# A change to a kernel

A Trainium2 kernel in Tile. Each change is traced through the code before it is run; then its result is given, and at the end why.

## The inputs

From the reference program:

~~~python
D_MODEL = 1024
BATCH = 1
SEQ = 256
DEPTH = 2
GRID_W = 64
CTX_LEN = 256
EPS = 1e-6
DEEPNORM_ALPHA = (2 * DEPTH) ** 0.25
DEEPNORM_BETA = (8 * DEPTH) ** -0.25
RET_HEADS = 8
RET_DK = 64
RET_DV = 128
RET_CHUNK = 128
RET_W = RET_HEADS * RET_DV
ATT_HEADS = 16
ATT_KV_HEADS = 4
ATT_DH = 64
ATT_W = ATT_HEADS * ATT_DH
Q_BLOCK = 128
ROPE_THETA = 10000.0
CONV_CH = 1024
CONV_K = 31
N_EXPERTS = 64
TOP_K = 8
N_GROUPS = 8
TOPK_GROUPS = 4
D_EXPERT = 256
D_SHARED = 256
ROUTED_SCALE = 2.5
MOE_BLOCK = 128
N_BRANCHES = 3
SPLIT_SIZES = (RET_HEADS * RET_DK, RET_HEADS * RET_DK, RET_W, RET_W,
               ATT_W, ATT_KV_HEADS * ATT_DH, ATT_KV_HEADS * ATT_DH,
               2 * CONV_CH, N_BRANCHES * D_MODEL)
D_IN = sum(SPLIT_SIZES)
kernel_name = 'hybrid_dit_retention_gqa_conformer_moe'
~~~

The reference program's inputs, by name, type and shape:

~~~text
x: float32 [1, 256, 1024]
c: float32 [1, 1024]
ctx: float32 [1, 256, 1024]
c_ctx: float32 [1024]
w_ada: float32 [2, 1024, 6144]
b_ada: float32 [2, 6144]
w_in: float32 [2, 1024, 9728]
ret_decay_logit: float32 [2, 2, 8]
att_q_norm: float32 [2, 64]
att_k_norm: float32 [2, 64]
conv_dw: float32 [2, 31, 1024]
conv_db: float32 [2, 1024]
conv_ln_g: float32 [2, 1024]
conv_ln_b: float32 [2, 1024]
w_ret_o: float32 [2, 1024, 1024]
w_att_o: float32 [2, 1024, 1024]
w_conv_o: float32 [2, 1024, 1024]
w_out: float32 [2, 1024, 1024]
ln1_g: float32 [2, 1024]
ln1_b: float32 [2, 1024]
w_router: float32 [2, 1024, 64]
router_bias: float32 [2, 64]
w_exp_gate: float32 [2, 64, 1024, 256]
w_exp_up: float32 [2, 64, 1024, 256]
w_exp_down: float32 [2, 64, 256, 1024]
w_sh_gate: float32 [2, 1024, 256]
w_sh_up: float32 [2, 1024, 256]
w_sh_down: float32 [2, 256, 1024]
ln2_g: float32 [2, 1024]
ln2_b: float32 [2, 1024]
~~~

## The kernel

This version passes the check below. Parts that the changes do not touch are left out, as marked.

~~~python
import numpy as np
from contextlib import ExitStack, contextmanager, nullcontext
import concourse.bass as bass
import concourse.tile as tile
from concourse import mybir
from concourse.bass import ds
from concourse.hw_specs import get_activation_tables
F32 = mybir.dt.float32
FR = mybir.dt.float32r
BF = mybir.dt.bfloat16
I32 = mybir.dt.int32
AF = mybir.ActivationFunctionType
OP = mybir.AluOpType
AX = mybir.AxisListType
PSUM = bass.MemoryType.PSUM
DRAM = bass.MemoryType.DRAM
D = 1024
T = 256
L = 2
EPS = 1e-6
ALPHA = (2 * L) ** 0.25
NE = 64
BIG = 3.0e38
# ... lines 24 to 33 stand in the diff
            88, 88, 88, 80, 76, 64, 64, 64, 64, 64, 64, 64, 64, 64, 64, 60, 60, 56, 56, 56, 48, 48, 48, 48, 48, 44, 44,
            44, 44, 40, 40, 36, 36, 36, 32, 32, 32, 28, 28, 28, 20],
        1: [144, 124, 112, 108, 104, 100, 88, 88, 84, 80, 76, 76, 64, 64, 64, 60, 60, 56, 52, 52, 52, 48, 44, 44, 40, 40, 40,
            40, 40, 40, 36, 36, 36, 36, 36, 32, 32, 32, 28, 28, 28, 28, 28, 24, 24, 24, 24, 20, 20, 20, 20, 20, 20, 16,
            16, 16, 16, 16, 16, 12, 12, 12, 12, 8]}
def spread(caps):
    kind = [(c > 64) + (c > 128) for c in caps]
    return sorted(range(NE), key=lambda s: ((kind[:s].count(kind[s]) + 0.5) / kind.count(kind[s]), s))
def blocks(cap):
    return [cap] if cap <= 128 else [128, cap - 128]
_C = {}
_off = 0
for _n, _w in (("ident", 128), ("iota", 128), ("iota64", 128), ("tok", 4),
               ("eid", 1), ("caps0", 64), ("caps1", 64), ("cos", 64), ("sin", 64),
               ("delta", 512), ("sel", 2), ("dummy", 1)):
# ... lines 49 to 52 left out
def body(ctx, tc, A, out, dbg=None):
    nc = tc.nc
    pe, act, dve, pool, sp = nc.tensor, nc.scalar, nc.vector, nc.gpsimd, nc.sync
    def mkpool(name, bufs, space=None):
        kw = {} if space is None else {"space": space}
        return ctx.enter_context(tc.tile_pool(name=name, bufs=bufs, **kw))
# ... lines 59 to 63 left out
        if dbg is not None and name in dbg:
            sp.dma_start(dbg[name], ap)
    nchunk = [0]
    def hilo(hi, lo, src, eng=dve):
        act.activation(hi, src, AF.Copy)
        eng.tensor_tensor(lo, src, hi, op=OP.subtract)
    WP, turns = [], {"raw": 0, "parts": 0}
    share = [0]
    @contextmanager
    def split_on_pool(every):
        share.append(share[0])
        share[0] = every
        yield
        share[0] = share.pop()
    @contextmanager
    def weight_pool(name, raw, parts, own=False):
        with tc.tile_pool(name=name, bufs=1, reuse_waits="tile") as p:
            WP.append(dict(pool=p, raw=raw, parts=parts, own=own))
# ... lines 82 to 88 stand in the diff
            if i < w[kind]:
                return w["pool"], w[kind]
            i -= w[kind]
    def load(ap):
        p, n = buffer("raw")
        w = p.tile([128, 2048], F32, name="raw", tag="raw", bufs=n)
        sp.dma_start(w, ap)
        return w
    def piece(w, j, nk):
        p, n = buffer("parts")
# ... lines 99 to 101 left out
        return tuple(z.rearrange("p (k n) -> p k n", k=nk) for z in (hi, lo))
# ... lines 103 to 107 left out
    def w_ada(l, j):
        return A["w_ada"][l * 24 + j]
    cv = consts.tile([128, 8, 2], F32, name="cv")
    sp.dma_start(cv, A["cond"].rearrange("p (k n) -> p k n", k=8))
    FIRST = (0, 4, 1, 5, 2, 6, 3, 7)
    ctx.enter_context(weight_pool("weights", 2, 3))
    start = ctx.enter_context(ExitStack())
    start.enter_context(weight_pool("w_start", 4, 0))
    first = [load(w_ada(0, j)) for j in FIRST[:3]]
    cst = consts.tile([128, NCONST], F32, name="cst")
    sp.dma_start(cst, A["consts"])
    def C(n, p=128):
        o, w = _C[n]
        return cst[:p, o:o + w]
    ident = C("ident")
    mean_d = consts.tile([128, 128], F32, name="mean_d")
    dve.memset(mean_d, 1.0 / D)
# ... lines 125 to 129 left out
    dve.tensor_scalar(upper_b, C("iota"), C("eid"), None, op0=OP.is_gt)
    eps = consts.tile([128, 1], F32, name="eps")
    dve.memset(eps, EPS)
    cosT = C("cos").rearrange("p (t f) -> p t f", t=2)
    sinT = C("sin").rearrange("p (t f) -> p t f", t=2)
    def bank(tag="mm", bufs=4):
        return ps.tile([128, 512], F32, name=tag, tag=tag, bufs=bufs)
    def mm(o, a, b, start, stop):
        ops = []
        for x, y in zip(a, b):
            ops += [(x[0], y[0]), (x[0], y[1])]
            if len(x) == 2:
                ops.append((x[1], y[0]))
        for i, (l_, r_) in enumerate(ops):
            pe.matmul(o, l_, r_, start=start and i == 0, stop=stop and i == len(ops) - 1)
    def rsqrt_small(P, o, var, n):
        v, a = (P.tile(list(o.shape), F32, name=z, tag="rs_" + z, bufs=2) for z in ("v", "a"))
        dve.tensor_scalar(v, var, n, EPS, op0=OP.mult, op1=OP.add)
        dve.tensor_scalar(o.bitcast(I32), v.bitcast(I32), 1, None, op0=OP.logical_shift_right)
        dve.tensor_scalar(o.bitcast(I32), o.bitcast(I32), -1.0, 1597463007.0, op0=OP.mult, op1=OP.add)
        for _ in range(3):
# ... lines 151 to 162 left out
    modrow = dr.tile([L, 2, 6 * D], F32, name="modrow")
# ... lines 164 to 166 left out
    sp.dma_start(lnT, A["lnT"].rearrange("p (i k) -> p i k", k=8))
    hb = consts.tile([128, 16, 512], FR, name="hb")
    def ada(l, chunks, loaded=()):
        def modulation(j, r):
            m = j // 4
            if m in MODT:
                q = bank("aux", 2)
                for i in range(2):
                    pe.matmul(q[:, 2 * i:2 * i + 2], r[:, i * 128:i * 128 + 128], C("sel", 5), start=True, stop=True)
                k0 = 2 * (j % 4)
                dve.tensor_scalar(modT[:, l, MODT[m], k0:k0 + 2], q[:, :4].rearrange("p (a b) -> p a b", a=2),
                                  1.0 if m in (1, 4) else 0.0, None, op0=OP.add)
            if m > 1:
                q = bank("aux", 2)
                pe.matmul(q[:2, :256], C("sel", 5), r, start=True, stop=True)
                s = wk.tile([2, 256], F32, name="adasum", tag="adasum")
                dve.tensor_scalar(s, q[:2, :256], 1.0 if m == 4 else 0.0, None, op0=OP.add)
                sp.dma_start(modrow[l, :, j * 256:j * 256 + 256], s)
        last = None
        for i, j in enumerate(chunks):
            w = slab(loaded[i] if i < len(loaded) else w_ada(l, j))
            p = bank()
            for k in range(8):
                wh, wl = (z[:, k % 4] for z in w[k // 4])
                pe.matmul(p[:4, :256], cv2[:, k], wh, start=k == 0, stop=False)
                pe.matmul(p[:2, :256], cv2[:, k, 0:2], wl, start=False, stop=k == 7)
            r = wk.tile([5, 256], F32, name="adarow", tag="adarow", bufs=4)
            sp.dma_start(r[4:5], A["b_ada"][l:l + 1, j * 256:j * 256 + 256])
            act.activation(r[0:4], p[:4, :256], AF.Copy)
            if last:
                modulation(*last)
            last = j, r
        modulation(*last)
    def bcast(P, ap, name, bufs=1):
        t = P.tile([128, D], F32, name=name, tag=name, bufs=bufs)
        sp.dma_start(t, ap.to_broadcast([128, D]))
        return t
    def mod_b(P, l, m, who, bufs=1):
        return bcast(P, modrow[l, who:who + 1, m * D:(m + 1) * D], f"mod{m}", bufs)
    lg = consts.tile([128, L * 16], F32, name="lg")
    sp.dma_start(lg, A["decay"].to_broadcast([128, L * 16]))
# ... lines 208 to 221 left out
    lgx = consts.tile([128, 3, L * 8], F32, name="lgx")
    lg4 = lg.rearrange("p (l w h) -> p l w h", l=L, w=2)
    lgo = lgx.rearrange("p i (l h) -> p i l h", l=L)
    dve.tensor_scalar(lgo[:, 0], lg4[:, :, 1], -1.0, None, op0=OP.mult)
    dve.tensor_scalar(lgo[:, 1], lg4[:, :, 0], 256.0, None, op0=OP.mult)
    dve.tensor_scalar(lgo[:, 2], lg4[:, :, 1], 256.0, None, op0=OP.mult)
    h2d = dr.tile([512, D], F32, name="h2d")
    yd = dr.tile([512 + 128, D], F32, name="yd")
    gd = dr.tile([2, 8, 128, 512], F32, name="gd")
    xd = dr.tile([512, D], F32, name="xd")
# ... lines 232 to 239 stand in the diff
        dve.tensor_tensor(f[:, 0], modT[:, l, m + 1], g, op=OP.mult)
        dve.tensor_tensor(f[:, 1], modT[:, l, m + 1], b, op=OP.mult)
        dve.tensor_tensor(f[:, 1], f[:, 1], modT[:, l, m], op=OP.add)
        return f[:, 0], f[:, 1]
    def enter(x, w, mod, hi, lo):
        for c in range(2):
            p = bank("tr", 2)
            h_ = actt("h_")
            for k in range(4):
                ks = slice(k * 128, k * 128 + 128)
                pe.transpose(p[:, ks], x[:, c * 512 + k * 128:c * 512 + k * 128 + 128], ident)
            for k in range(4):
                ks = slice(k * 128, k * 128 + 128)
                f, b = (z[:, 4 * c + k, w:w + 1] for z in mod)
                if k % 2:
                    dve.tensor_scalar(h_[:, ks], p[:, ks], f, b, op0=OP.mult, op1=OP.add)
                else:
                    act.activation(h_[:, ks], p[:, ks], AF.Identity, bias=b, scale=f)
            hilo(hi[:, 4 * c:4 * c + 4], lo[:, 4 * c:4 * c + 4], h_.rearrange("p (k n) -> p k n", k=4))
# ... lines 259 to 261 left out
    def row(name):
        return wk.tile([128, D], F32, name=name, tag="row", bufs=4)
    h4 = lambda z: z.rearrange("p a (h e) -> p a h e", e=64)
    def rope(P, o, src):
        nh = src.shape[2]
        c_ = cosT[:, :, None, :].to_broadcast([128, 2, nh, 32])
        s__ = sinT[:, :, None, :].to_broadcast([128, 2, nh, 32])
        x1, x2 = src[:, :, :, 0:32], src[:, :, :, 32:64]
        for o_, y1, y2, op in ((o[:, :, :, 0:32], c_, s__, OP.subtract), (o[:, :, :, 32:64], s__, c_, OP.add)):
# ... lines 271 to 274 left out
    def mix(l):
        hT = [(hb[:, k], hb[:, 8 + k]) for k in range(8)]
        NQ = 512 if l == 0 else T
        NT = NQ // 128
        NS = NQ // T
        B2 = 1 if l == 0 else 2
        def wi(s):
            return slab(A["w_in"][l * 38 + s])
        def wo(i, s):
            return slab(A["w_o"][(l * 4 + i) * 4 + s])
        def projT(w, n):
            o = [bank(), bank()]
            for h in range(2):
                for c in range(2):
                    mm(o[c][:, :n], [tuple(z[:, k, c * 128:c * 128 + 128] for z in w[h]) for k in range(4)],
                       [tuple(z[:, :n] for z in hT[4 * h + k]) for k in range(4)], h == 0, h == 1)
            return o
        def proj(w, src, nt):
            o = [bank().rearrange("p (a b) -> p a b", a=2) for _ in range(nt // 2)]
            for t in range(nt):
                for h in range(2):
                    mm(o[t // 2][:, t % 2], [tuple(z[:, t * 128:t * 128 + 128] for z in src[4 * h + k]) for k in range(4)],
                       [tuple(z[:, k] for z in w[h]) for k in range(4)], h == 0, h == 1)
            return o
        merged, early = [], set()
        with pool_of(f"mix{l}") as M:
            def newT():
                return [tuple(M.tile([128, NQ], FR, name="bT", tag="bT", bufs=16) for _ in range(2)) for _ in range(8)]
            def gates(br, s, ahead=False):
                gate = projT(wi(S_GT + br * 4 + s), NQ)
                sg = []
                for i in range(2):
                    sg.append(actt("sg")[:, :NQ])
                    act.activation(sg[i], gate[i][:, :NQ], AF.Copy if ahead else AF.Sigmoid)
# ... lines 309 to 312 left out
            def merge(br, bT):
              with split_on_pool(SHARE["merge"][l]):
                for s in range(4):
                    if (br, s) in early:
                        sg = []
                        for i in range(2):
                            sg.append(actt("sg")[:, :NQ])
# ... lines 320 to 324 left out
                    b = [bank(), bank()]
                    for h in range(2):
                        for c in range(2):
                            mm(b[c][:, :NQ], [tuple(z[:, k, c * 128:c * 128 + 128] for z in w[h]) for k in range(4)],
                               [bT[4 * h + k] for k in range(4)], h == 0, h == 1)
                    for i in range(2):
                        if len(merged) < 8:
                            if i == 0:
                                mg = row("mg")
                            m = mg[:, i * NQ:i * NQ + NQ]
                            dve.tensor_tensor(m, b[i][:, :NQ], sg[i], op=OP.mult)
                            merged.append(m)
# ... lines 337 to 340 left out
            with pool_of(f"conv{l}") as PC:
                conv_tile, conv_norm, conv_out = conv(l, PC, NQ, NS, lambda t: projT(wi(S_CU + t), NQ), newT)
                with pool_of(f"ret{l}") as P, split_on_pool(SHARE["ret"][l]):
# ... lines 344 to 351 left out
                    merge(0, bT)
                conv_norm()
                merge(2, conv_out(newT()))
            with pool_of(f"att{l}") as P, split_on_pool(SHARE["att"][l]):
                bT = newT()
                for p in attention(l, P, NQ, NS, NT, B2, lambda s, nt: proj(wi(s), hT, nt), bT):
                    ada(l, range(8 + 4 * p, 12 + 4 * p))
                    if p in EARLY[1]:
                        gates(1, p, True)
                merge(1, bT)
        return merged
    def norm(x_):
# ... lines 364 to 369 left out
        dve.tensor_scalar(y.bitcast(I32), v.bitcast(I32), 1, None, op0=OP.logical_shift_right)
        dve.tensor_scalar(y.bitcast(I32), y.bitcast(I32), -1.0, 1597463007.0, op0=OP.mult, op1=OP.add)
# ... lines 372 to 375 left out
        dve.tensor_scalar(x_, x_, mv[:, 0:1], y, op0=OP.subtract, op1=OP.mult)
    def conv(l, P, NQ, NS, proj_t, newT):
        cpk = P.tile([128, 8, 34], F32, name="cpk")
        sp.dma_start(cpk, A["conv"][l].rearrange("p (t n) -> p t n", t=8))
        v = lambda z: z.rearrange("p (s n) -> p s n", s=NS)
        ys = []
        def conv_tile(t):
# ... lines 383 to 395 left out
            ys.append(y)
        def conv_norm():
            mean_p = bank("aux", 2)
            for t in range(8):
                pe.matmul(mean_p[:, :NQ], mean_d, ys[t], start=t == 0, stop=t == 7)
            var_p = bank("aux", 2)
            for t in range(8):
                dve.tensor_tensor(ys[t], ys[t], mean_p[:, :NQ], op=OP.subtract)
# ... lines 404 to 417 left out
    def retention(l, P, NQ, NS, NT, B2, proj_r, proj_t, bT):
        delta = C("delta").rearrange("p (j i) -> p j i", j=2)
        def two(name, dt=F32):
            return P.tile([128, 2, T], dt, name=name, tag=name, bufs=2)
        def decays(head):
            gf, gb = lg[:, l * 16 + head:l * 16 + head + 1], lg[:, l * 16 + 8 + head:l * 16 + 9 + head]
# ... lines 424 to 438 left out
        for half in range(2):
            qT, kT = [], []
            for s0, nt, dst in ((S_RQ, NT, qT), (S_RK, 4, kT)):
                bs = proj_r(s0 + half, nt)
                z = row("z").rearrange("p (t n) -> p t n", t=4)
                rope(P, h4(z[:, 0:2]), h4(bs[0]))
                if nt == 4:
                    act.activation(z[:, 2:4], bs[1], AF.Copy)
                for pr in range(2):
                    p = bank("tr", 2)
# ... lines 449 to 453 left out
                    dst.append((hi, lo))
            for pr in range(2):
                vb = proj_r(S_RV + half * 2 + pr, 4)
                vh, vl = (wk.tile([128, 4, 256], FR, name=n, tag="row", bufs=4) for n in ("vh", "vl"))
# ... lines 458 to 461 left out
                for hh in range(2):
                    rgs.append(P.tile([128, NQ], F32, name="rg", tag="rg", bufs=2))
                    act.activation(rgs[hh], gt[hh][:, :NQ], AF.Silu)
                ln_exp_set()
                for hh in range(2):
                    head = half * 4 + pr * 2 + hh
                    ml, mx = masks.pop(head)
                    if head < 7:
                        masks[head + 1] = decays(head + 1)
                    o = 64 * hh
                    yp = bank()
                    for w in range(NS):
                        qs = slice(w * T, w * T + T)
                        pairs = [(0, ml), (1, mx)] if w == 0 else [(1, ml)]
                        for ip, (kp, mk) in enumerate(pairs):
                            s_p = bank("tr", 2)
                            for j in range(2):
                                js = slice(kp * T + j * 128, kp * T + j * 128 + 128)
                                mm(s_p[:, j * T:j * T + T], [tuple(z[o:o + 64, js] for z in kT[pr])],
                                   [tuple(z[o:o + 64, qs] for z in qT[pr])], True, True)
# ... lines 482 to 485 left out
                            vs = slice(hh * 128, hh * 128 + 128)
# ... lines 487 to 489 left out
                    act.activation(y, yp[:, :NQ], AF.Copy)
                    mp = bank("aux", 2)
                    pe.matmul(mp[:, :NQ], mean_e, y, start=True, stop=True)
                    dve.tensor_tensor(y, y, mp[:, :NQ], op=OP.subtract)
                    sq = actt("sq")[:, :NQ]
                    act.activation(sq, y, AF.Square)
                    vp = bank("aux", 2)
# ... lines 497 to 500 left out
                    dve.tensor_tensor(y, y, rgs[hh], op=OP.mult)
                    hilo(bT[head][0], bT[head][1], y)
                yield half * 2 + pr
    def attention(l, P, NQ, NS, NT, B2, proj_r, bT):
        nrm = P.tile([128, 2, 64], F32, name="nrm")
        sp.dma_start(nrm.rearrange("p a e -> p (a e)"), A["qk_norm"][l:l + 1].to_broadcast([128, 128]))
        dve.tensor_scalar(nrm[:, 0], nrm[:, 0], 0.125, None, op0=OP.mult)
        def heads(s, nt, which):
# ... lines 509 to 513 left out
            for i, b in enumerate(bs):
# ... lines 515 to 518 left out
            for i, (b, o) in enumerate(zip(bs, (zn, z[:, 2:4]))):
                o = h4(o)
                dve.tensor_tensor(o, b, rr[:, i, :, :, None].to_broadcast([128, 2, 4, 64]), op=OP.mult)
                pool.tensor_tensor(o, o, nrm[:, which, None, None, :].to_broadcast([128, 2, 4, 64]), op=OP.mult)
            rope(P, h4(z[:, 0:2]), h4(zn))
            return z
        def turned(z, pr, nt, n, tag, bufs):
            p = bank("tr", 2)
# ... lines 527 to 543 left out
        for s in range(4):
            g = s // 2
            for pr in range(2):
                qh, ql = qT[s][pr]
                if pr == 0:
                  with tc.high_priority(offset=-QLOW):
# ... lines 550 to 553 left out
                for w in range(NS):
                    k0 = 0 if w == 0 else 2
                    nk = 4 - k0
                    ob = bank().rearrange("p (a b) -> p a b", a=2)
                    for hh in range(2):
                        o = 64 * hh
                        pth = P.tile([128, 4, T], FR, name="pth", tag="pth", bufs=2)
                        ptl = P.tile([128, 4, T], FR, name="ptl", tag="ptl", bufs=2)
                        for qt in range(2):
                            qs = slice(w * T + qt * 128, w * T + qt * 128 + 128)
                            s_p = bank("aux", 2)[:, :nk * 128]
                            mm(s_p, [(qh[o:o + 64, qs], ql[o:o + 64, qs])],
                               [tuple(z_[o:o + 64, k0 * 128:512] for z_ in kT[g])], True, True)
# ... lines 567 to 572 left out
                            tp = bank("tr", 2)
# ... lines 574 to 578 left out
                        mm(ob[:, hh], [(vh[:, k0 + k, vs], vl[:, k0 + k, vs]) for k in range(nk)],
                           [(pth[:, k], ptl[:, k]) for k in range(nk)], True, True)
                    for hh in range(2):
                        o = 64 * hh
                        qs = slice(w * T, w * T + T)
                        hilo(dst[0][o:o + 64, qs], dst[1][o:o + 64, qs], ob[o:o + 64, hh])
    def moe(l, merged, x_src):
        NT = 4 if l == 0 else 2
        NQ = NT * 128
        NS = NT // 2
        caps = CAPS[l]
        seq = spread(caps)
        with pool_of(f"moe{l}") as K, ExitStack() as es:
            def keep(name, shape, dt=F32):
                return K.tile(shape, dt, name=name)
            eid = keep("eid", [1, 64], I32)
# ... lines 595 to 603 stand in the diff
            for k in range(8):
                hilo(mT[k][0], mT[k][1], merged[k])
            mod = after_norm(l, 2, 4 * l)
            gb, bb = bcast(R, A["ln"][l, 0:1], "lng"), bcast(R, A["ln"][l, 1:2], "lnb")
            wr = actt("wr")
            sp.dma_start(wr, A["w_router"][l])
            w2 = rt("w2", [128, 8, 128], FR)
            hilo(w2[:, :, 0:64], w2[:, :, 64:128], wr.rearrange("p (k n) -> p k n", k=8))
            rb = rt("rb", [128, 64])
            sp.dma_start(rb, A["router_bias"][l:l + 1].to_broadcast([128, 64]))
            h2T = [[S.tile([128, 8, 128], FR, name=f"h2T{t}{z}") for z in range(2)] for t in range(NT)]
# ... lines 615 to 617 left out
            def choose(t):
                lgp = bank("aux", 2)
                for k in range(8):
                    pe.matmul(lgp[:, 0:128], h2T[t][0][:, k], w2[:, k], start=k == 0, stop=False)
                    pe.matmul(lgp[:, 0:64], h2T[t][1][:, k], w2[:, k, 0:64], start=False, stop=k == 7)
                lg2 = R.tile([128, 64], F32, name="lg2", tag="lg2", bufs=2)
                act.activation(lg2, lgp[:, 64:128], AF.Copy)
# ... lines 625 to 627 left out
                top, gs, gt, gm, et, gsum = (R.tile([128, n], F32, name=z, tag=z, bufs=2) for z, n in (
# ... lines 629 to 636 left out
                dve.tensor_scalar(gm, gm, -BIG, None, op0=OP.is_equal)
                kept = gm[:, :, None].to_broadcast([128, 8, 8])
                sel8 = sel[:, t].rearrange("p (g e) -> p g e", e=8)
                dve.tensor_tensor(sel8, sel8, kept, op=OP.mult)
                dve.tensor_scalar(gm, gm, 1.0, BIG, op0=OP.subtract, op1=OP.mult)
# ... lines 642 to 650 left out
                p = bank("tr", 2)
                pe.transpose(p[:64, :128], gate[:, t], ident)
                act.activation(gateT[:, t * 128:t * 128 + 128], p[:64, :128], AF.Copy)
            def project(g):
                o = {t: [bank(), bank()] for t in g}
                def part(t, s, w):
                    for h in range(2):
                        mm(o[t][s // 2][:, s % 2 * 256:s % 2 * 256 + 256],
                           [tuple(z[:, t * 128:t * 128 + 128] for z in mT[4 * h + k]) for k in range(4)],
                           [tuple(z[:, k] for z in w[h]) for k in range(4)], h == 0, h == 1)
                for s in range(4):
                    w = slab(A["w_o"][(l * 4 + 3) * 4 + s])
                    for t in g:
                        part(t, s, w)
                return o
            with split_on_pool(SHARE["out"]):
# ... lines 667 to 673 stand in the diff
                    o = project(g)
                    for t in g:
                        x = xr[t]
                        for c in range(2):
                            cs = slice(c * 512, c * 512 + 512)
                            y = actt("yo")
                            dve.tensor_tensor(y, o[t][c], g2[:, cs], op=OP.mult)
                            dve.scalar_tensor_tensor(x[:, cs], x[:, cs], ALPHA, y, op0=OP.mult, op1=OP.add)
# ... lines 682 to 697 stand in the diff
                pe.matmul(cp[:, 0:64], ones_b, mb[:, t], start=t == 0, stop=t == NT - 1)
            for t in range(NT):
                pe.matmul(cp[:64, 64:65], mb[:, t], ones_b[:, 0:1], start=t == 0, stop=t == NT - 1)
            key, kcol, rank = rt("key", [64, 64]), rt("kcol", [64, 1]), rt("rank", [64, 1])
            dve.scalar_tensor_tensor(key, cp[:64, 0:64], 64.0, C("iota", 64)[:, 0:64], op0=OP.mult, op1=OP.subtract)
            dve.scalar_tensor_tensor(kcol, cp[:64, 64:65], 64.0, C("eid", 64), op0=OP.mult, op1=OP.subtract)
            dve.tensor_scalar(key, key, kcol, None, op0=OP.is_gt)
            dve.tensor_reduce(rank, key, axis=AX.X, op=OP.add)
            perm = rt("perm", [64, 64])
            dve.tensor_scalar(perm, C("iota", 64)[:, 0:64], rank, None, op0=OP.is_equal)
            ep = bank("aux", 2)
            pe.matmul(ep[0:1, 0:64], C("eid", 64), perm, start=True, stop=True)
            dve.tensor_copy(eid, ep[0:1, 0:64])
            pp = bank("aux", 2)
# ... lines 712 to 715 left out
            dve.scalar_tensor_tensor(posm, tiles(pp), 1.0, m, op0=OP.add, op1=OP.mult)
            dve.tensor_scalar(posm, posm, 1.0, None, op0=OP.subtract)
            p = bank("tr", 2)
            for t in range(NT):
                pe.transpose(p[:64, t * 128:t * 128 + 128], posm[:, t], ident)
            act.activation(posT, p[:64, :NQ], AF.Copy)
            for src, dst in ((gateT, gts), (posT, pos)):
                q = bank("aux", 2)
                for t in range(NT):
                    pe.matmul(q[:, t * 64:t * 64 + 64], src[:, t * 128:t * 128 + 128], perm, start=True, stop=True)
                act.activation(dst, tiles(q), AF.Copy)
            pool.tensor_copy(vals[:, :, :, 0], C("tok")[:, :NT, None].to_broadcast([128, NT, 64]))
            pool.memset(vals[:, :, :, 1:2], 1.0)
            pool.tensor_copy(vals[:, :, :, 2], gts)
            dve.tensor_tensor(over, pos, C(f"caps{l}")[:, None, :].to_broadcast([128, NT, 64]), op=OP.is_ge)
            ov = rt("ov", [128, 1])
            dve.tensor_reduce(ov, over, axis=AX.XY, op=OP.add)
            op_ = bank("aux", 2)
# ... lines 734 to 736 left out
            def weights(src, j):
                return chunk(src[:, j * 2048:j * 2048 + 2048], 2)
            def halves_gu(w, h, o, xh):
                for i in range(2):
                    mm(o, [xh(4 * h + 2 * i + k) for k in range(2)], [tuple(z[:, k] for z in w[i]) for k in range(2)],
                       h == 0 and i == 0, h == 1 and i == 1)
            def swiglu(o, b, n):
                sg = K.tile([128, 256], F32, name="sgl", tag="sgl", bufs=2)
                act.activation(sg[:n], b[:n, 0:256], AF.Silu)
                dve.tensor_tensor(o[:n], b[:n, 256:512], sg[:n], op=OP.mult)
            def hidden_T(hid, n):
                p = bank("tr", 2)
                for f in range(2):
                    pe.transpose(p[:, f * n:f * n + n], hid[:n, f * 128:f * 128 + 128], ident[:n, :n])
# ... lines 751 to 786 stand in the diff
            for i in range(2):
                w = WP[0]["pool"].tile([128, 2048], F32, name="raw", tag="raw", bufs=WP[0]["raw"])
# ... lines 789 to 826 stand in the diff
                pool.indirect_dma_start(out=xg[:rows_], out_offset=None, in_=h2d[:],
                                        in_offset=bass.IndirectOffsetOnAxis(ap=ix[:rows_, 0:1], axis=0))
                return xg
            def slot():
                nslot[0] += 1
                return hb[:, nslot[0] % 16].rearrange("p (k n) -> p k n", k=4)
            def turned(xg, rows_):
                n = 64 if rows_ <= 64 else rows_
                xt = [slot() for _ in range(2 if n == 64 else 4)]
                for c in range(2):
                    p = bank("tr", 2)
                    for k in range(4):
                        pe.transpose(p[:, k * n:k * n + n], xg[:n, (4 * c + k) * 128:(4 * c + k) * 128 + 128],
                                     ident[:n, :n])
                    pv = p[:, :4 * n].rearrange("p (k n) -> p k n", k=4)
                    if n == 64:
                        hilo(xt[c][:, :, 0:64], xt[c][:, :, 64:128], pv)
                    else:
                        hilo(xt[c][:, :, :n], xt[2 + c][:, :, :n], pv)
# ... lines 846 to 852 stand in the diff
                order += [(s, 0), (s, 1)] if s < 64 else []
                order += [(s - 1, 2)] if s else []
            index = {c: i for i, c in enumerate(order)}
            raws, parts = [], []
            def ahead(n_raw, n_parts):
                while len(raws) < min(n_raw, len(order)):
                    s, j = order[len(raws)]
                    if s not in regs:
                        regs[s] = sp.value_load(eid[0:1, seq[s]:seq[s] + 1], min_val=0, max_val=63)
                    src = A["w_exp"][ds(regs[s] + l * 64, 1)].rearrange("o p n -> p (o n)")
                    raws.append(load(src[:, j * 2048:j * 2048 + 2048]))
                while len(parts) < min(n_parts, 256):
                    q = len(parts)
                    c = index[q // 4, q % 4 // 2]
                    ahead(c + 1, 0)
                    parts.append(piece(raws[c], q % 2, 2))
            LP, LR = 5, 4
            def take(s, i):
# ... lines 871 to 878 stand in the diff
                xhs[s] = [fetch(tabs[s][b][1], n) for b, n in enumerate(blk(s))]
            def finish_in(s):
                if s < 64:
                    xhs[s] = [turned(xg, n) for xg, n in zip(xhs[s], blk(s))]
            def gate_up(s, i):
                if s >= 64:
                    return
                if i == 0:
                    os_[s] = [bank() for _ in blk(s)]
                w = take(s, i)
                for b, n in enumerate(blk(s)):
                    xh = xhs[s][b]
                    mm(os_[s][b][:128 if n <= 64 else n], [xh(2 * i + k) for k in range(2)],
                       [tuple(z[:, k] for z in w) for k in range(2)], i == 0, i == 3)
            def activate(s):
                if s >= 64:
                    return
                hids[s] = []
                for b, n in enumerate(blk(s)):
                    o = os_[s][b]
                    hid = E.tile([128, 256], F32, name="hidp", tag="hidp", bufs=3)
                    if n <= 64:
                        hs_ = actt("hs_")[:64]
                        act.activation(hs_, o[64:128], AF.Copy)
# ... lines 903 to 906 left out
                    hids[s].append(hid)
            def turn_hidden(s):
                if s < 0:
                    return
                shs[s] = []
                for hid, n in zip(hids[s], blk(s)):
                    n = max(n, 64)
                    hT_ = E.tile([128, 2, 128], F32, name="hT_", tag="hT_", bufs=4)
                    act.activation(hT_[:, :, :n], hidden_T(hid, n), AF.Copy)
                    shs[s].append(hT_)
            def down(s):
                if s < 0:
                    return
                ys = [row("y") for _ in blk(s)]
                ahead(index[s, 2] + 1, 0)
                w = raws[index[s, 2]].rearrange("p (c f n) -> p c f n", c=2, f=2)
                for c in range(2):
                    cs = slice(c * 512, c * 512 + 512)
                    for b, n in enumerate(blk(s)):
                        m = max(n, 64)
                        yo = bank()
                        for f in range(2):
                            pe.matmul(yo[:m], shs[s][b][:, f, :m], w[:, c, f], start=f == 0, stop=f == 1)
                        act.activation(ys[b][:n, cs], yo[:n], AF.Copy, scale=tabs[s][b][0][:n, 2:3])
                for b, n in enumerate(blk(s)):
                    pool.indirect_dma_start(out=yd[:], in_=ys[b][:n], in_offset=None, compute_op=OP.add,
                                            out_offset=bass.IndirectOffsetOnAxis(ap=tabs[s][b][1][:n, 1:2], axis=0))
            def general():
                acc = [row(f"acc{t}") for t in range(NT)]
                parts_ = [[hb[:, 4 * t + 2 * z:4 * t + 2 * z + 2].rearrange("p a (k n) -> p (a k) n", n=128)
                           for z in range(2)] for t in range(NT)]
                for t in range(NT):
                    sp.dma_start(acc[t], h2d[t * 128:t * 128 + 128])
                    for c in range(2):
                        p = bank("tr", 2)
# ... lines 942 to 946 left out
                    sp.dma_start(acc[t], yd[t * 128:t * 128 + 128])
                with tc.For_i(0, 64, 1) as s:
                    e = sp.value_load(eid[0:1, ds(s, 1)], min_val=0, max_val=63)
                    gcol = K.tile([128, 4], F32, name="gcol", tag="gcol", bufs=2)
                    dve.tensor_copy(gcol[:, :NT], over[:, :, ds(s, 1)].rearrange("p t o -> p (t o)"))
                    def add(t, c, o):
                        cs = slice(c * 512, c * 512 + 512)
                        dve.scalar_tensor_tensor(acc[t][:, cs], o, gcol[:, t:t + 1], acc[t][:, cs],
                                                 op0=OP.mult, op1=OP.add)
                    dense(A["w_exp"][ds(e + l * 64, 1)].rearrange("o p n -> p (o n)"),
                          lambda t, k: tuple(z[:, k] for z in parts_[t]), add)
# ... lines 958 to 979 stand in the diff
                    start(s + 2)
# ... lines 981 to 988 stand in the diff
                gb, bb = bcast(P, A["ln"][l, 2:3], "lng"), bcast(P, A["ln"][l, 3:4], "lnb")
                if l + 1 < L:
                    mod = after_norm(l + 1, 0, 4 * l + 2)
                xs = []
                for t in range(NT):
                    xs.append(row("x2"))
                    sp.dma_start(xs[t], x1d[t * 128:t * 128 + 128])
                for t in range(NT):
                    if t % 2 == 0:
                        g5 = mod_b(P, l, 5, t // 2, 2)
                    f = P.tile([128, D], F32, name="f", tag="f", bufs=4)
                    sp.dma_start(f, yd[t * 128:t * 128 + 128])
# ... lines 1001 to 1005 left out
                    dve.tensor_tensor(xs[t], xs[t], gb, op=OP.mult)
                    pool.tensor_tensor(xs[t], xs[t], bb, op=OP.add)
# ... lines 1008 to 1010 left out
    for t in range(4):
        rows.append(row("x_"))
        sp.dma_start(rows[t], A["tokens"][t * 128:t * 128 + 128])
    ada(0, FIRST, first)
    for t in range(4):
        enter_mix(rows[t], t, (modT[:, 0, 1], modT[:, 0, 0]))
    with pool_of("start") as P:
        z = P.tile([128, D], F32, name="z0")
        pool.memset(z, 0.0)
        act.dma_start(yd[512:640], z)
    start.close()
    for l in range(L):
        with weight_pool(f"w_mix{l}", *MIX_WEIGHTS[l]):
            merged = mix(l)
        moe(l, merged, A["tokens"] if l == 0 else xd)
def constants():
    c = np.zeros((128, NCONST), np.float32)
    def put(n, v):
# ... lines 1029 to 1031 left out
    put("ident", np.eye(128))
    put("iota", np.arange(128)[None])
    put("iota64", (p % 64)[None])
    put("tok", np.arange(4)[None] * 128 + p[:, None])
    put("eid", p[:, None])
    put("caps0", np.array(CAPS[0])[None])
    put("caps1", np.array(CAPS[1])[None])
# ... lines 1039 to 1043 left out
    put("cos", np.cos(ang).reshape(2, 128, 32).transpose(1, 0, 2).reshape(128, 64))
    put("sin", np.sin(ang).reshape(2, 128, 32).transpose(1, 0, 2).reshape(128, 64))
    j = (np.arange(2)[None, :, None] * 128 + p[:, None, None])
    i = np.arange(256)[None, None, :]
    put("delta", (i - j).reshape(128, 512))
# ... lines 1049 to 1051 left out
    put("sel", sel)
    put("dummy", 512 + p[:, None])
    return c
def pack(i):
# ... lines 1056 to 1061 left out
    a["tokens"] = np.concatenate([g["x"][0], g["ctx"][0]], 0)
# ... lines 1063 to 1067 left out
    cu = w[:, :, 4608:6656].reshape(L, D, 2, 8, 128).transpose(0, 1, 3, 2, 4).reshape(L, D, 2048)
    aq = w[:, :, 3072:4096].reshape(L, D, 2, 2, 4, 64).transpose(0, 1, 2, 4, 3, 5).reshape(L, D, 1024)
    ao = g["w_att_o"].reshape(L, 2, 2, 4, 64, D).transpose(0, 1, 3, 2, 4, 5).reshape(L, D, D)
    a["w_in"] = slabs(np.concatenate([w[:, :, :3072], aq, w[:, :, 4096:4608], cu, w[:, :, 6656:]], 2))
    wo = np.stack([g["w_ret_o"], ao, g["w_conv_o"], g["w_out"]], 1)
    a["w_o"] = slabs(wo.reshape(L * 4, D, D))
# ... lines 1074 to 1086 left out
    a["w_shared"] = ffn(g["w_sh_gate"], g["w_sh_up"], g["w_sh_down"])
    return {k: np.ascontiguousarray(v) for k, v in a.items()}
def kernel(**inputs):
# ... lines 1090 to 1093 left out
    A = {k: nc.dram_tensor(f"in_{k}", v.shape, mybir.dt.from_np(v.dtype), kind="ExternalInput").ap() for k, v in a.items()}
    out = nc.dram_tensor("out_0", (T, D), F32, kind="ExternalOutput").ap()
    with tile.TileContext(nc) as tc, ExitStack() as ctx:
        body(ctx, tc, A, out)
    r = run_bass_kernel_spmd(nc, [{f"in_{k}": v for k, v in a.items()}], core_ids=[0])
    return np.asarray(r.results[0]["out_0"]).reshape(1, T, D)
~~~

## The check

Each version is built for the chip and then run in the instruction-level simulator with its race detector on. The run must end, and the outputs must be finite and agree with the reference within bounds. A version can fail by a data race, a semaphore race, a deadlock, NaN or inf, wrong values, a read of memory that it has not written, or a refusal by the build. The simulator fills memory that was never written with NaN and refuses most reads of bytes that still belong to an earlier tile. Tile gives a tile its slot at its first write; tiles of one tag take their slots in the order in which the code first writes them, while other ready work may be reordered; a deadlock over slots is found when the kernel is built.

## Change 1, to the kernel above

~~~diff
--- before.py
+++ after.py
@@ -24,10 +24,10 @@
 LOWP = 300
 GLOW = 300
 EARLY = ((), (0,1,2,3))
-QLOW = 200
+QLOW = 350
 POOL_CONV = {0: (), 1: ()}
 MIX_WEIGHTS = {0: (0, 0), 1: (1, 1)}
-SHARE = {'ret': (1, 2), 'merge': (0, 0), 'att': (2, 2), 'out': 0, 'ada': 0, 'shared': 0}
+SHARE = {'ret': (1, 2), 'merge': (0, 0), 'att': (2, 2), 'out': 0, 'ada': 1, 'shared': 0}
 LN_EXP = list(get_activation_tables("")).index("natural_log_exp_and_others")
 GROUPS = {0: ((0, 1), (2, 3)), 1: ((0,), (1,))}
 CAPS = {0: [240, 204, 168, 164, 160, 152, 148, 144, 140, 128, 124, 120, 120, 116, 112, 112, 108, 104, 100, 100, 92, 92, 88,
@@ -82,7 +82,8 @@
             yield
             WP.pop()
     def buffer(kind):
-        scopes = WP[-1:] if kind == "raw" and WP[-1]["own"] else WP
+        scopes = [w for w in WP if w["own"]] if kind == "raw" else []
+        scopes = scopes or WP
         i = turns[kind] % sum(w[kind] for w in scopes)
         turns[kind] += 1
         for w in scopes:
@@ -232,8 +233,8 @@
     x1d = dr.tile([512, D], F32, name="x1d")
     def actt(name):
         return wk.tile([128, 512], F32, name=name, tag="act", bufs=3)
-    def pool_of(name):
-        return tc.tile_pool(name=name, bufs=1, reuse_waits="tile")
+    def pool_of(name, side=None):
+        return tc.tile_pool(name=name, bufs=1, reuse_waits="tile", side=side)
     def after_norm(l, m, ln):
         f = wk.tile([128, 2, 8, 2], F32, name="fuse", tag="fuse", bufs=1)
         g, b = (lnT[:, ln + i, :, None].to_broadcast([128, 8, 2]) for i in range(2))
@@ -595,9 +596,10 @@
             pos, gts, over = (keep(n, [128, NT, 64]) for n in ("pos", "gts", "over"))
             vals = keep("vals", [128, NT, 64, 3])
             ovi = keep("ovi", [128, 1], I32)
-            fes = es.enter_context(ExitStack())
-            R = fes.enter_context(pool_of(f"route{l}"))
-            S = fes.enter_context(pool_of(f"tokens{l}"))
+            tokens = es.enter_context(ExitStack())
+            S = tokens.enter_context(pool_of(f"tokens{l}", "right"))
+            routing = es.enter_context(ExitStack())
+            R = routing.enter_context(pool_of(f"route{l}"))
             def rt(name, shape, dt=F32):
                 return R.tile(shape, dt, name=name)
             mT = [(hb[:, k, :NQ], hb[:, 8 + k, :NQ]) for k in range(8)]
@@ -667,7 +669,7 @@
                 xr = {}
                 for g in GROUPS[l]:
                     w = g[0] // 2
-                    g2 = mod_b(R, l, 2, w, 2)
+                    g2 = mod_b(R, l, 2, w)
                     for t in g:
                         xr[t] = row("xr")
                         sp.dma_start(xr[t], x_src[t * 128:t * 128 + 128])
@@ -682,16 +684,6 @@
                         norm(x)
                         enter(x, w, mod, h2T[t][0], h2T[t][1])
                         choose(t)
-                for t in range(NT):
-                    if t % 2 == 0:
-                        m4, m3 = (mod_b(R, l, m, t // 2) for m in (4, 3))
-                    dve.tensor_tensor(xr[t], xr[t], gb, op=OP.mult)
-                    pool.tensor_tensor(xr[t], xr[t], bb, op=OP.add)
-                    act.dma_start(x1d[t * 128:t * 128 + 128], xr[t])
-                    h_ = R.tile([128, D], F32, name="h2", tag="h2", bufs=2)
-                    dve.tensor_tensor(h_, xr[t], m4, op=OP.mult)
-                    pool.tensor_tensor(h_, h_, m3, op=OP.add)
-                    act.dma_start(h2d[t * 128:t * 128 + 128], h_)
             tiles = lambda z: z[:, :NT * 64].rearrange("p (t e) -> p t e", t=NT)
             cp = bank("aux", 2)
             for t in range(NT):
@@ -751,36 +743,89 @@
                 return p[:, :2 * n].rearrange("p (f n) -> p f n", f=2)
             def hid_tiles():
                 return [K.tile([128, 2, 128], FR, name="hid2", tag="hid2", bufs=8) for _ in range(2)]
-            def dense(src, hx, use):
-                bks = [bank() for _ in range(NT)]
+            def dense(src, hx, use, tiles=range(NT)):
+                bks = {t: bank() for t in tiles}
                 for h in range(2):
                     w = weights(src, h)
-                    for t in range(NT):
+                    for t in tiles:
                         halves_gu(w, h, bks[t], lambda k: hx(t, k))
-                sh = []
-                for t in range(NT):
+                sh = {}
+                for t in tiles:
                     hid = K.tile([128, 256], F32, name="hid", tag="hid", bufs=2)
                     swiglu(hid, bks[t], 128)
                     hh, hl = hid_tiles()
                     hilo(hh, hl, hidden_T(hid, 128))
-                    sh.append((hh, hl))
+                    sh[t] = hh, hl
                 w = weights(src, 2)
                 for c in range(2):
-                    for t in range(NT):
+                    for t in tiles:
                         o = bank()
                         mm(o, [tuple(z[:, f] for z in sh[t]) for f in range(2)],
                            [tuple(z[:, f] for z in w[c]) for f in range(2)], True, True)
                         use(t, c, o)
-            if l == 0:
-                ada(1, FIRST)
-            ysh = [row("ysh") for _ in range(NT)]
+            def blk(s):
+                return blocks(caps[seq[s]])
+            GN = 8
+            pend, ohs, tabs = [], {}, {}
+            def one_hot(s):
+                ohs[s] = []
+                for b, n in enumerate(blk(s)):
+                    oh = K.tile([128, NT, 128], F32, name="oh", tag="oh", bufs=2)
+                    io = C("iota64") if n <= 64 else C("iota")[:, 0:128]
+                    dve.scalar_tensor_tensor(oh, io[:, None, :].to_broadcast([128, NT, 128]), b * 128.0,
+                                             pos[:, :, seq[s]:seq[s] + 1].to_broadcast([128, NT, 128]),
+                                             op0=OP.add, op1=OP.is_equal)
+                    ohs[s].append(oh)
+            def table(s, flush=False):
+                for oh in ohs.pop(s):
+                    if not pend:
+                        pend.append(bank("aux", 2))
+                    j = len(pend) - 1
+                    for t in range(NT):
+                        pe.matmul(pend[0][:, j * 3:j * 3 + 3], oh[:, t], vals[:, t, seq[s]], start=t == 0, stop=t == NT - 1)
+                    pend.append(s)
+                if len(pend) <= GN and s < 63 and not flush:
+                    return
+                m = len(pend) - 1
+                tab = K.tile([128, GN + 1, 3], F32, name="tab", tag="tab", bufs=4)
+                act.activation(tab[:, :m], pend[0][:, :3 * m].rearrange("p (s c) -> p s c", c=3), AF.Copy)
+                ix = K.tile([128, GN + 1, 2], I32, name="ix", tag="ix", bufs=4)
+                fx = K.tile([128, GN + 1], F32, name="fx", tag="fx", bufs=2)
+                dve.tensor_copy(ix[:, :m, 0], tab[:, :m, 0])
+                dve.tensor_scalar(fx[:, :m], tab[:, :m, 1], -1.0, C("dummy"), op0=OP.add, op1=OP.mult)
+                dve.tensor_tensor(ix[:, :m, 1], tab[:, :m, 0], fx[:, :m], op=OP.subtract)
+                for j, e in enumerate(pend[1:]):
+                    tabs.setdefault(e, []).append((tab[:, j], ix[:, j]))
+                pend.clear()
+            for s in range(3):
+                one_hot(s)
+                table(s, s == 2)
+            for t in range(NT):
+                if t % 2 == 0:
+                    m4, m3 = (mod_b(R, l, m, t // 2) for m in (4, 3))
+                dve.tensor_tensor(xr[t], xr[t], gb, op=OP.mult)
+                pool.tensor_tensor(xr[t], xr[t], bb, op=OP.add)
+                act.dma_start(x1d[t * 128:t * 128 + 128], xr[t])
+                h_ = R.tile([128, D], F32, name="h2", tag="h2", bufs=2)
+                dve.tensor_tensor(h_, xr[t], m4, op=OP.mult)
+                pool.tensor_tensor(h_, h_, m3, op=OP.add)
+                act.dma_start(h2d[t * 128:t * 128 + 128], h_)
+            routing.close()
+            ysh = {}
             def put(t, c, o):
+                if c == 0:
+                    ysh[t] = row("ysh")
                 act.activation(ysh[t][:, c * 512:c * 512 + 512], o, AF.Copy)
-            dense(A["w_shared"][l], lambda t, k: tuple(z[:, k] for z in h2T[t]), put)
-            for t in range(NT):
-                act.dma_start(yd[t * 128:t * 128 + 128], ysh[t])
-            fes.close()
-            es.enter_context(weight_pool(f"w_moe{l}", 5, 3, True))
+                if c == 1:
+                    act.dma_start(yd[t * 128:t * 128 + 128], ysh[t])
+            for i, g in enumerate(GROUPS[0] if l == 0 else (range(NT),)):
+                dense(A["w_shared"][l], lambda t, k: tuple(z[:, k] for z in h2T[t]), put, g)
+                if l == 0 and i == 0:
+                    with split_on_pool(SHARE["ada"]):
+                        ada(1, FIRST)
+            es.enter_context(weight_pool(f"w_moe{l}", 5, 0, True))
+            tokens.close()
+            es.enter_context(weight_pool(f"p_moe{l}", 0, 3))
             es.enter_context(split_on_pool(4))
             E = es.enter_context(pool_of(f"slots{l}"))
             xgs = []
@@ -789,38 +834,6 @@
                 pool.memset(w, 0.0)
                 xgs += [w[:, :D], w[:, D:]]
             turn, nslot = [0], [0]
-            GN = 8
-            pend, ohs = [], {}
-            def one_hot(s):
-                ohs[s] = []
-                for b, n in enumerate(blk(s)):
-                    oh = E.tile([128, NT, 128], F32, name="oh", tag="oh", bufs=3)
-                    io = C("iota64") if n <= 64 else C("iota")[:, 0:128]
-                    dve.scalar_tensor_tensor(oh, io[:, None, :].to_broadcast([128, NT, 128]), b * 128.0,
-                                             pos[:, :, seq[s]:seq[s] + 1].to_broadcast([128, NT, 128]),
-                                             op0=OP.add, op1=OP.is_equal)
-                    ohs[s].append(oh)
-            def table(s):
-                for oh in ohs.pop(s):
-                    if not pend:
-                        pend.append(bank("aux", 2))
-                    j = len(pend) - 1
-                    for t in range(NT):
-                        pe.matmul(pend[0][:, j * 3:j * 3 + 3], oh[:, t], vals[:, t, seq[s]], start=t == 0, stop=t == NT - 1)
-                    pend.append(s)
-                if len(pend) <= GN and s < 63:
-                    return
-                m = len(pend) - 1
-                tab = E.tile([128, GN + 1, 3], F32, name="tab", tag="tab", bufs=4)
-                act.activation(tab[:, :m], pend[0][:, :3 * m].rearrange("p (s c) -> p s c", c=3), AF.Copy)
-                ix = E.tile([128, GN + 1, 2], I32, name="ix", tag="ix", bufs=4)
-                fx = E.tile([128, GN + 1], F32, name="fx", tag="fx", bufs=2)
-                dve.tensor_copy(ix[:, :m, 0], tab[:, :m, 0])
-                dve.tensor_scalar(fx[:, :m], tab[:, :m, 1], -1.0, C("dummy"), op0=OP.add, op1=OP.mult)
-                dve.tensor_tensor(ix[:, :m, 1], tab[:, :m, 0], fx[:, :m], op=OP.subtract)
-                for j, e in enumerate(pend[1:]):
-                    tabs.setdefault(e, []).append((tab[:, j], ix[:, j]))
-                pend.clear()
             def fetch(ix, rows_):
                 xg = xgs[turn[0] % len(xgs)]
                 turn[0] += 1
@@ -846,7 +859,7 @@
                 if n == 64:
                     return lambda k: (xt[k // 4][:, k % 4],)
                 return lambda k: (xt[k // 4][:, k % 4, :n], xt[2 + k // 4][:, k % 4, :n])
-            tabs, xhs, os_, hids, shs = {}, {}, {}, {}, {}
+            xhs, os_, hids, shs = {}, {}, {}, {}
             regs = {}
             order = []
             for s in range(65):
@@ -871,8 +884,6 @@
                 q = 4 * s + i
                 ahead(index[s, i // 2] + LR, q + LP + 1)
                 return parts[q]
-            def blk(s):
-                return blocks(caps[seq[s]])
             def start(s):
                 if s >= 64:
                     return
@@ -958,22 +969,25 @@
                 for t in range(NT):
                     sp.dma_start(yd[t * 128:t * 128 + 128], acc[t])
             ahead(2, 0)
-            for s in range(GN + 2):
-                one_hot(s)
-                table(s)
             start(0)
             flag = nc.values_load(ovi[0:1, 0:1], min_val=0, max_val=8 * NQ)
             with tc.If(flag > 0):
                 general()
             with tc.manual_schedule():
+                made = 3
                 finish_in(0)
                 start(1)
-                one_hot(GN + 2)
+                one_hot(made)
                 for s in range(65):
-                    n = s + GN + 2
                     gate_up(s, 0)
-                    if n < 64:
-                        table(n)
+                    late = []
+                    for _ in range(2 if made < s + GN + 3 else 1):
+                        if made < 64:
+                            if late:
+                                one_hot(made)
+                            table(made, s < 2)
+                            made += 1
+                            late.append(made)
                     turn_hidden(s - 1)
                     gate_up(s, 1)
                     finish_in(s + 1)
@@ -981,8 +995,8 @@
                     gate_up(s, 2)
                     gate_up(s, 3)
                     activate(s)
-                    if n + 1 < 64:
-                        one_hot(n + 1)
+                    if made < 64:
+                        one_hot(made)
                     down(s - 1)
             es.close()
             with pool_of(f"post{l}") as P:
~~~

### Trace

1. The hunks, in order.
- `QLOW` 200 to 350: a priority offset in `attention`. `SHARE['ada']` 0 to 1: more splits go to GpSimd.
- `buffer`: "raw" tiles come from every `own` scope in `WP`, else from all of `WP`; kinds "raw", "parts".
- `pool_of` gains `side`.
- `tokens{l}` (S, holds `h2T`) opens first, on the right; `route{l}` (R) second; two stacks.
- `g2` (tag "mod2") goes from 2 slots to 1.
- The `x1d`/`h2d` loop is removed here; tags "row", "h2", "mod3", "mod4".
- `dense` takes a tile list; `blk`, `one_hot`, `table` move up into pool K ("oh" 3 to 2 slots); three tables are built early; the loop returns; `routing.close()`; `ysh` rows are made in `put`; `ada(1, FIRST)` sits between two `dense` calls; weight pools split into (5,0,own) and (0,3).
- The old `one_hot`/`table`, `tabs` and `blk` definitions go.
- The ten-table prologue goes; the schedule loop builds tables through `made`.

2. `buffer`. Before `w_moe` opens no printed scope is `own`, so `scopes = scopes or WP` gives the old behaviour. Afterwards `WP` holds weights (2,3), w_moe (5,0,own), p_moe (0,3). Raw sums to 5, all from w_moe. Parts sums to 3+0+3 = 6; `i < 0` is false for w_moe, so it is skipped. Both counts equal the old ones.

3. Pool order. The left side holds K, then R; R closes; `w_moe` opens; `tokens.close()` frees the right side; `p_moe` and E open. Each side stays last-in first-out provided `side="right"` is a separate stack; the Trainium skill does not say. `w_moe` (5 × 8 KiB) now lives beside S (layer 0: 8 × 4 KiB). Before, R and S were live together, and R held at least `lng`, `lnb`, two mod2, mod3, mod4, two h2 (32 KiB) and `w2` (4 KiB). K gains oh 2 × 2 KiB, tab 4 × 108 B, ix 4 × 72 B, fx 2 × 36 B, about 5 KiB, while R sheds 4 KiB of mod2. In the expert phase oh drops one slot. The total cannot be formed from the printed lines; the growth is small.

4. `g2` with one slot. Group (0,1) reads `g2` in `dve.tensor_tensor(y, o[t][c], g2[:, cs])`. The second DMA into "mod2" needs those reads done, and they depend on `project` of the first group and other work written earlier in the code. No cycle forms.

5. Can `table` be missing an entry when `start` reads `tabs[s]`? The order `spread(CAPS[0])`: 9 two-block experts (240 to 140), 19 of 128 to 76, 36 of 64 or less. Keys: 36-class 0.0139, 0.0417, 0.0694, 0.0972, 0.125, 0.153, 0.181; 19-class 0.0263, 0.0789, 0.132, 0.184; 9-class 0.0556, 0.167, 0.278. Two-block positions are therefore s = 3, s = 10, then 17 (10 + 5 + 2 keys sort first), 24, and onward about every 7.
- Prologue: s = 0, 1, 2, flushed at 2, m = 3.
- s = 0: made 3 < 11, tables 3 and 4, each flushed; `start(2)` finds its entry.
- s = 1: tables 5 and 6 flushed; `start(3)` is served; made = 7.
- s = 2: tables 7, 8; `start(4)`. s = 3: tables 9, 10, m = 5; `start(5)`. s = 4: tables 11, 12, m = 7; `start(6)`.
- s = 5: 13 < 16, table 13 makes `len(pend)` 9 > GN and flushes 7 to 13; `start(7)` follows the table block and is served. Table 14 opens a new group.
- s = 6: 15 < 17, tables 15, 16. s = 7: 17 < 18, tables 17, 18. s = 8: 19 < 19 is false, one table; from then made = s + 11.
- The group from 14 reaches m = 8 at table 20 (s = 9); `start(14)` is at s = 12. Later groups span at most 8 experts with a lead of 9, so they flush in time. Table 63 (s = 52) flushes by `s < 63`.
Layer 1 has only one two-block expert, at mid sequence: the group from 7 fills at table 14, the second table of s = 5, still ahead of `start(7)`. The margin is zero but sufficient. `one_hot(made)` precedes every `ohs.pop`: first table from the previous trip's tail, second under `if late`.

6. Sizes. m stays at most 9 = GN + 1, 27 PSUM columns. Each `start=True` clears bits only after the previous three-column group has finished its NT matmuls, and the Trainium skill's page "PSUM — Partial Sum Buffer" states that the clear leaves data in place.

7. "oh" with 2 slots. `one_hot(s)` makes at most two tiles, and `table(s)` reads them before the next `one_hot` in code order. At s = 0: `one_hot(3)` fills both, `table(3)` frees both, `one_hot(4)` proceeds. Reads of `pos` and `vals` follow their writes `act.activation(dst, tiles(q))` and the three pool writes, which cover all three fields.

8. "tab"/"ix" with 4 slots, now flushed more often. Allocation order: A {0,1,2}, B {3}, C {4}, D {5}, E {6}, F {7..13}. The prologue and s = 0 allocate A, B, C. At s = 1, `table(5)` takes the fourth slot, and `table(6)` needs a fifth while A to D are live. The readers of A include `scale=tabs[s][b][0][:n, 2:3]` and the scatter offset `tabs[s][b][1][:n, 1:2]` in `down(0)`, `down(1)`, `down(2)`, which the code places at the ends of trips 1, 2 and 3. B, C, D are read later still. So the write `act.activation(tab[:, :m], ...)` for E, in trip 1, needs a slot that frees only in trip 3.

9. Does reordering rescue it? These lines lie inside `with tc.manual_schedule():`; its semantics are not printed, and the name points to program order. In program order the ScalarE copy for E stands ahead of the `down(2)` activations on the same queue, which "PSUM — Partial Sum Buffer" gives as strict FIFO. E waits for A's release, the release waits for `down(2)`, and `down(2)` is queued behind E. VectorE has the same cycle: `dve.tensor_copy(ix...)` for E waits for the scatter of `down(2)`, which needs `swiglu` for expert 2 from trip 2, behind it on VectorE. If the scheduler could defer E, the cycle would loosen: E's "aux" bank and F's bank fill both slots, and expert work uses "mm" and "tr". F would then need B free after `down(3)`, with oh tiles and tables stalled only at the third bank. The deadlock thus rests on fixed order. It arises in both layers, since the forced flushes do not depend on caps.

10. The "row" tag, 4 slots. Four `xr` stay live until the moved loop, and the printed routing code between takes no row. `ysh` is first written after that loop, two per `dense` call in layer 0, each stored at c = 1 after both halves are written.

11. `dense` with tile pairs uses 2 of 4 "mm" banks, then output banks; `ada(1, FIRST)` writes `modT[:, 1]`, read in the post phase. The splitting under `share` = 1 is in lines left out. The gather from `h2d` and the scatter into `yd` still follow their stores in code order on tracked DRAM tiles.

12. Weighing. Indices, space and data order close. The one fault is the fifth live tab/ix tile at `table(6)` against `bufs=4`, a slot cycle under the manual order, which the build would find. The forecast is a deadlock; a pass remains possible only if the manual block defers the blocked write.

Verdict before the run: it deadlocks (chance of passing: 12 in 100).

### Result

The version deadlocked.

~~~text
DeadlockException: Deadlock detected!
Tile adarow_21746 (needed by I-21747, InstDMACopy from kernel.py::195) is waiting for a slot of tag 'adarow' (without tag= or offset=, a tile's tag is its name) of pool 'work' (bufs=4); all of that tag's slots are held by adarow_21234, adarow_21264, adarow_21299, adarow_21334.
Tile raw_17118 (needed by I-17119, InstDMACopy from kernel.py::96) is waiting for a slot of tag 'raw' (without tag= or offset=, a tile's tag is its name) of pool 'weights' (bufs=2); all of that tag's slots are held by raw_9600, raw_9602.
Tile tab_10156 (needed by I-10157, InstActivation from kernel.py::791) is waiting for a slot of tag 'tab' (without tag= or offset=, a tile's tag is its name) of pool 'moe0' (bufs=4); all of that tag's slots are held by tab_10042, tab_10056, tab_10142, tab_8998.
Tile tr_10187 (needed by I-10188, InstMatmult from kernel.py::852) is waiting for a slot of tag 'tr' (without tag= or offset=, a tile's tag is its name) of pool 'psum' (bufs=2); all of that tag's slots are held by tr_10164, tr_10180.
Tile raw_10325 (needed by I-10326, InstDMACopy from kernel.py::96) is waiting for a slot of tag 'raw' (without tag= or offset=, a tile's tag is its name) of pool 'w_moe0' (bufs=5); all of that tag's slots are held by raw_10088, raw_10168, raw_10210, raw_10221, raw_10276.
If the tiles on a line above must be live at the same time, raise bufs= for their tag or give some of them another tag.
  line 1110, in kernel: with tile.TileContext(nc) as tc, ExitStack() as ctx:
~~~

## Trying a fix

Step 8 found it: `tab_10156`, wanted by the copy at line 791 in `moe0`, is the fifth table, and `bufs=4` is filled by the four earlier ones. `ix` shares the count. Flushing once per early trip, after its second table, fits both tags without extra space.

~~~diff
--- before.py
+++ after.py
@@ -986,5 +986,5 @@
                             if late:
                                 one_hot(made)
-                            table(made, s < 2)
+                            table(made, s < 2 and bool(late))
                             made += 1
                             late.append(made)
~~~

The groups become {0,1,2}, {3,4}, {5,6}, then {7..13} in layer 0 or {7..14} in layer 1. Three are live in trips 1 to 3, and the first is free before trip 5 writes the fourth. `start(3)` runs in trip 1, after {3,4} is flushed, and `start(5)` in trip 3, so no entry is missing. No bytes are added. The left-out lines and the unseen space total with two pool sides remain the risk. Chance of passing: 80 in 100.

The patched version passed the check.

The run confirms that one forced flush per early trip fits four slots; the patched version was not run on a chip. The patch cures the fault for the check. It gives up part of the change: tables 3 and 5 now wait for 4 and 6 before their copy. No message named "ix", so its shortage was counted, not shown. The space risk in the forecast did not arise.

## Why change 1 failed

The rule comes from the message: tiles of one tag that are live together need a slot each. A slot is not freed while its last reader stands behind the write that waits for it.

Before the change the same `bufs=4` was enough. `table` had no forced flush, so apart from the last one a tile covered at least eight blocks, and few were live at once.

On a chip. The build stops while the instructions are being ordered, so no program exists and nothing reaches a chip.

The trace in hindsight. Step 8 decided it, and the counts of step 5 (9, 19, 36; positions 3, 10, 17, 24) recompute.

Step 9 took program order from the name `manual_schedule`; the deadlock shows that the blocked write was not bypassed. Its VectorE cycle on ix rested on left-out lines of `activate`, and the message does not name it; the patched version lowers the count of both tags by the one line.

Steps 3 and 11 rested on the meaning of `side`, a space total that could not be formed, and left-out splitting. The patched version keeps those lines and passed, which settles them for the check.

To carry over. When a change allocates tiles of one tag more often or keeps them live longer, list each allocation of the tag beside the last reader of each tile, in a loop by trip. A new tile that finds all `bufs` slots taken can be written only if the last reader of one of them does not have to come after that write, as it does here under the fixed order.
